# A change to a kernel

A Trainium2 kernel in raw Bass. Each change is traced through the code before it is run; then its result is given, and at the end why.

## The inputs

From the reference program:

~~~python
D_MODEL = 1024
BATCH = 1
SEQ = 256
DEPTH = 1
N_META = 16
EPS = 1e-6
MLA_HEADS = 8
Q_LORA = 384
KV_LORA = 256
QK_NOPE = 64
QK_ROPE = 32
V_DIM = 64
ROPE_BASE = 10000.0
Q_BLOCK = 128
LRU_WIDTH = D_MODEL
LRU_BLOCKS = 8
LRU_BW = LRU_WIDTH // LRU_BLOCKS
CONV_WIDTH = 4
LRU_C = 8.0
N_EXPERTS = 32
TOP_K = 4
D_FF = D_MODEL
SWIGLU_ALPHA = 1.702
SWIGLU_LIMIT = 7.0
EXPERT_BLOCK = 128
OFF_CQ = 0
OFF_CKV = OFF_CQ + Q_LORA
OFF_KR = OFF_CKV + KV_LORA
OFF_RX = OFF_KR + QK_ROPE
OFF_RG = OFF_RX + LRU_WIDTH
OFF_GATE = OFF_RG + LRU_WIDTH
D_IN = OFF_GATE + 2 * D_MODEL
kernel_name = 'hybrid_mla_rglru_moe_meta'
_drawn_inputs = setup_inputs
def setup_inputs(seed: int = 0) -> dict:
    key = jax.random.key(seed)
    ks = jax.random.split(key, 32)
    f32 = jnp.float32
    def nrm(k, shape, scale):
        return jax.random.normal(k, shape, f32) * scale
    def gain(k, shape):
        return 1.0 + 0.01 * jax.random.normal(k, shape, f32)
    L = DEPTH
    a0 = jax.random.uniform(ks[13], (L, LRU_WIDTH), f32, 0.9, 0.999)
    return {
        'x': nrm(ks[0], (BATCH, SEQ, D_MODEL), 1.0),
        'meta_tokens': nrm(ks[1], (N_META, D_MODEL), 1.0),
        'norm_mix_g': gain(ks[2], (L, D_MODEL)),
        'w_in': nrm(ks[3], (L, D_MODEL, D_IN), D_MODEL ** -0.5),
        'b_gate': nrm(ks[4], (L, 2 * D_MODEL), 0.02),
        'q_norm_g': gain(ks[5], (L, Q_LORA)),
        'w_uq': nrm(ks[6], (L, Q_LORA, MLA_HEADS * (QK_NOPE + QK_ROPE)), Q_LORA ** -0.5),
        'kv_norm_g': gain(ks[7], (L, KV_LORA)),
        'w_ukv': nrm(ks[8], (L, KV_LORA, MLA_HEADS * (QK_NOPE + V_DIM)), KV_LORA ** -0.5),
        'w_ao': nrm(ks[9], (L, MLA_HEADS * V_DIM, D_MODEL), (MLA_HEADS * V_DIM) ** -0.5),
        'conv_w': nrm(ks[10], (L, CONV_WIDTH, LRU_WIDTH), CONV_WIDTH ** -0.5),
        'conv_b': nrm(ks[11], (L, LRU_WIDTH), 0.02),
        'w_rg_a': nrm(ks[12], (L, LRU_BLOCKS, LRU_BW, LRU_BW), LRU_BW ** -0.5),
        'b_rg_a': nrm(ks[14], (L, LRU_WIDTH), 0.02),
        'w_rg_x': nrm(ks[15], (L, LRU_BLOCKS, LRU_BW, LRU_BW), LRU_BW ** -0.5),
        'b_rg_x': nrm(ks[16], (L, LRU_WIDTH), 0.02),
        'rg_lambda': jnp.log(a0) - jnp.log1p(-a0),
        'w_ro': nrm(ks[17], (L, LRU_WIDTH, D_MODEL), LRU_WIDTH ** -0.5),
        'w_out': nrm(ks[18], (L, D_MODEL, D_MODEL), D_MODEL ** -0.5),
        'norm_ffn_g': gain(ks[19], (L, D_MODEL)),
        'w_router': nrm(ks[20], (L, D_MODEL, N_EXPERTS), D_MODEL ** -0.5),
        'b_router': nrm(ks[21], (L, N_EXPERTS), 0.01),
        'w_up': nrm(ks[22], (L, N_EXPERTS, D_MODEL, 2 * D_FF), D_MODEL ** -0.5),
        'b_up': nrm(ks[23], (L, N_EXPERTS, 2 * D_FF), 0.02),
        'w_down': nrm(ks[24], (L, N_EXPERTS, D_FF, D_MODEL), D_FF ** -0.5),
        'b_down': nrm(ks[25], (L, N_EXPERTS, D_MODEL), 0.02),
        'norm_final_g': gain(ks[26], (D_MODEL,)),
    }
def setup_inputs(seed=0):
    import zlib
    import numpy as np
    out = dict(_drawn_inputs(seed))
    spreads = {}
    factors = {'b_gate': 3.245,
     'q_norm_g': 4.503,
     'kv_norm_g': 3.686,
     'b_rg_a': 33.802,
     'b_rg_x': 13.977,
     'b_up': 5.218,
     'b_down': 20.99,
     'norm_final_g': 176.431,
     'conv_b': 3.084,
     'norm_ffn_g': 3.097,
     'b_router': 4.33}
    for name, (base, spread) in spreads.items():
        noise = np.random.default_rng([zlib.crc32(name.encode()), seed]).standard_normal(out[name].shape)
        drawn = base * np.exp(spread * noise) if base else spread * noise
        out[name] = __import__('jax').numpy.asarray(drawn.astype(out[name].dtype))
    for name, factor in factors.items():
        out[name] = (out[name] * factor).astype(out[name].dtype)
    return out
~~~

## The kernel

This version passes the check below. Parts that the changes do not touch are left out, as marked.

~~~python
import math
from contextlib import ExitStack
import numpy as np
import concourse.bass as bass
from concourse import mybir
F32 = mybir.dt.float32
I32 = mybir.dt.int32
ALU = mybir.AluOpType
ACT = mybir.ActivationFunctionType
AX_X = mybir.AxisListType.X
P = 128
D = 1024
N_META = 16
SEQ = 256
T = SEQ + N_META
EPS = 1e-6
HEADS = 8
Q_LORA, KV_LORA = 384, 256
NOPE, ROPE, VD = 64, 32, 64
QD = NOPE + ROPE
ROPE_BASE = 10000.0
CONV = 4
LRU_C = 8.0
E = 32
TOP_K = 4
F = 1024
ALPHA, LIMIT = 1.702, 7.0
OFF_CQ = 0
OFF_CKV = OFF_CQ + Q_LORA
OFF_KR = OFF_CKV + KV_LORA
OFF_RX = OFF_KR + ROPE
OFF_RG = OFF_RX + D
OFF_GATE = OFF_RG + D
KT = D // P
QT = Q_LORA // P
KVT = KV_LORA // P
TT = SEQ // P
SCALE = (NOPE + ROPE) ** -0.5
GELU_C = math.sqrt(2.0 / math.pi)
MASKED = -3.0e38
SLOTS = 16
SLOT = 2048
CAP = 64
BLOCKS = SEQ // CAP
UNROLL = 4
PAIRED = (E - 12) // UNROLL
PER_EXPERT = 12
SPAN = 2
HALVED = (0, 4, 5, 10, 11)
UNITS_E = PER_EXPERT // SPAN
NCOL = E * BLOCKS + UNROLL
VEC_ROWS = [("norm_mix_g", 8), ("q_norm_g", 3), ("kv_norm_g", 2), ("b_gate", 16), ("conv_w", 32),
            ("conv_b", 8), ("b_rg_a", 8), ("b_rg_x", 8), ("rg_lambda", 8), ("norm_ffn_g", 8)]
VEC_AT = {}
# ... lines 55 to 58 left out
NVEC = _n
CA = {}
# ... lines 61 to 64 left out
NCA = _n
CB = {}
# ... lines 67 to 70 left out
NCB = _n
def constants():
# ... lines 73 to 83 left out
    a[:, slice(*CA["rot"])] = np.tile(rot, (P // ROPE, 1))
    a[:, slice(*CA["fold"])] = np.tile(np.eye(ROPE, dtype=np.float32), (P // ROPE, 1))
    inv = (np.float32(ROPE_BASE) ** (-np.arange(0, ROPE, 2, dtype=np.float32) / np.float32(ROPE))).astype(np.float32)
    ang = np.arange(T, dtype=np.float32)[:, None] * inv[None, :]
    a[:, slice(*CA["cos"])] = np.tile(np.cos(ang).astype(np.float32).T, (2 * P // ROPE, 1))
    a[:, slice(*CA["sin"])] = np.tile(np.sin(ang).astype(np.float32).T, (2 * P // ROPE, 1))
# ... lines 90 to 96 left out
def mixer_loads():
    loads = [("in", 0, 256), ("in", 256, 256), ("in", 512, 160), ("in", OFF_RX, 256), ("in", OFF_RG, 256),
             ("uq", 0, 384), ("uq", 384, 384), ("ukv", 0, 1024), ("gates", 0, 2)]
    for p in range(1, 4):
        loads += [("in", OFF_RX + 256 * p, 256), ("in", OFF_RG + 256 * p, 256), ("gates", 2 * p, 2)]
    loads += [("in", OFF_GATE + D + 256 * p, 256) for p in range(4)]
    loads += [("ro", 256 * p, 256) for p in range(4)]
    for h in range(2):
        loads += [("in", OFF_GATE + 512 * h, 256), ("in", OFF_GATE + 512 * h + 256, 256), ("ao", 512 * h, 512)]
    loads += [("out", 2 * r, 2) for r in range(4)]
    return loads
LOADS = mixer_loads()
M0 = len(LOADS)
MIX_LANDINGS = [len(range(s, M0, SLOTS)) for s in range(SLOTS)]
def load_width(kind, w):
    return {"in": KT * w, "ro": KT * w, "uq": QT * w, "ukv": KVT * w, "ao": 4 * w, "out": 2 * D, "gates": 4 * P}[kind]
# ... lines 113 to 128 left out
def layer(nc, x_in, xT_in, vec_in, ca_in, cb_in, w_mix,
          norm_ffn_g, w_router, b_router, w_exp, b_up, b_down, norm_final_g, out):
    with ExitStack() as ctx:
        def sb(name, shape, dt=F32):
            return ctx.enter_context(nc.sbuf_tensor(name, shape, dt))
        def sem(name):
            return ctx.enter_context(nc.semaphore(name))
        ring = sb("ring", [P, SLOTS, SLOT])
# ... lines 137 to 139 left out
        WORK = 22944
        SPARE = 32
        work = sb("work", [P, WORK])
        ps = ctx.enter_context(nc.psum_tensor("ps", [P, 8, 512], F32))
        at = [0]
        def view(n, start=None):
            a = at[0] if start is None else start
            if start is None:
                at[0] += n
            assert a + n <= WORK, (a, n)
            return work[:, a:a + n]
# ... lines 151 to 171 left out
        PT = view(2 * 512, cq_at).rearrange("p (b k q) -> p b k q", b=2, k=4)
        PTm = view(2 * P, cq_at + 1024).rearrange("p (b q) -> p b q", b=2)[0:2 * N_META, :, :]
        S = view(2 * 2 * T, gel_at + KT * SEQ + 256).rearrange("p (b h t) -> p b h t", b=2, h=2)
# ... lines 175 to 190 left out
        UNIT = SPAN * SLOT
        LATE = SPARE + 4 * UNIT
# ... lines 193 to 195 left out
        X = view(TT * D, LATE + 2048).rearrange("p (i d) -> p i d", i=TT)
# ... lines 197 to 199 left out
        actT = view(512, LATE + 3584).rearrange("p (j t) -> p j t", j=4)
# ... lines 201 to 206 left out
        actT2 = view(512, LATE + 4736).rearrange("p (j t) -> p j t", j=4)
# ... lines 208 to 230 left out
        def ring_unit(j):
            s = (M0 + SPAN * j) % SLOTS
            return ring[:, s:s + SPAN, :].rearrange("p s n -> p (s n)")
        def spare_unit(j):
            return view(UNIT, SPARE + UNIT * j)
        RING = [ring_unit(j) for j in range(6)] + [spare_unit(0), spare_unit(1), ring_unit(6), ring_unit(7),
                                                   spare_unit(2), spare_unit(3)]
        NR = len(RING)
        assert NR == 2 * UNITS_E and M0 % 4 == 0
        PAIR = [ring[:, (M0 + 4 * j) % SLOTS:(M0 + 4 * j) % SLOTS + 4, :].rearrange("p s n -> p (s n)") for j in range(3)]
# ... lines 241 to 243 left out
        fin = RING[0][:, 0:TT * D].rearrange("p (i d) -> p i d", i=TT)
# ... lines 245 to 252 left out
        def v(name, i):
            c = VEC_AT[name] + i
            return vec[:, c:c + 1]
        sm_n = [0]
        def col(n):
            a = sm_n[0]
            sm_n[0] += n
            assert sm_n[0] <= 160
            return small[:, a:a + n]
# ... lines 262 to 285 left out
        slot_loaded = [sem(f"slot_loaded{s}") for s in range(SLOTS)]
        unit_loaded = [sem(f"unit{r}_loaded") for r in range(2 * UNITS_E)]
        pair_loaded = [sem(f"pair{q}_loaded") for q in range(UNITS_E)]
        weights_used = sem("weights_used")
# ... lines 290 to 332 left out
        f_sumsq, f_std, f_rs, gained, fin_dve, fin_act, out_stored = (
            sem(n) for n in ("f_sumsq", "f_std", "f_rs", "gained", "fin_dve", "fin_act", "out_stored"))
# ... lines 335 to 345 left out
        JOB = {job: n for n, job in enumerate(jobs)}
        UNITS = [(g, b) for g in range(HEADS // 2) for b in range(TT)]
        NU = len(UNITS)
# ... lines 349 to 352 left out
        def nk(b):
            return N_META + P * (b + 1)
        @block.sync
        def _(spe):
# ... lines 357 to 359 left out
            for n, (kind, a, w) in enumerate(LOADS):
                s = n % SLOTS
                if n >= SLOTS:
                    spe.wait_ge(weights_used, n - SLOTS + 1)
                used = load_width(kind, w)
                spe.dma_start(ring[:, s, 0:used], w_mix[n, :, 0:used]).then_inc(slot_loaded[s], 16)
                if n == 5:
                    for k in range(TT):
                        spe.dma_start(X[:, k, :], x_in[0, P * k:P * k + P, :]).then_inc(x_in_s, 16)
            def fetch(n, c):
                r = UNITS_E * (n % 2) + c
                spe.dma_start(RING[r], w_exp[n, c // 2, :, UNIT * (c % 2):UNIT * (c % 2) + UNIT]).then_inc(unit_loaded[r], 16)
            for c in range(6):
                spe.wait_ge(weights_used, M0 - SLOTS + SPAN * (c + 1))
                fetch(0, c)
            spe.wait_ge(proj_done, len(jobs))
# ... lines 376 to 380 left out
            for c in (2, 3):
                spe.wait_ge(weights_used, M0 - SLOTS + SPAN * (c + 5))
                fetch(1, c)
            spe.wait_ge(xn2_ready, TT + 1)
            fetch(1, 4)
            for n in range(2, 8):
                for c in range(UNITS_E):
                    r = UNITS_E * (n % 2) + c
                    used = M0 + PER_EXPERT * (n - 2) + SPAN * c
                    if n < 4 and r in HALVED:
                        for h in range(SPAN):
                            spe.wait_ge(weights_used, used + h + 1)
                            spe.dma_start(RING[r][:, SLOT * h:SLOT * h + SLOT],
                                          w_exp[n, c // 2, :, UNIT * (c % 2) + SLOT * h:UNIT * (c % 2) + SLOT * h + SLOT])\
                               .then_inc(unit_loaded[r], 16)
                    else:
                        spe.wait_ge(weights_used, used + SPAN)
                        fetch(n, c)
            def fetch_pair(it, u, p):
                spe.dma_start(PAIR[3 * (u % 2) + p], w_exp[it * UNROLL + (u + 8), p, :, :])\
                   .then_inc(pair_loaded[3 * (u % 2) + p], 16)
            with spe.Fori(0, PAIRED) as it:
                for u in range(UNROLL):
                    for p in range(3):
                        spe.wait_ge(weights_used, it * (UNROLL * PER_EXPERT) + (M0 + PER_EXPERT * (u + 6) + 4 * (p + 1)))
                        fetch_pair(it, u, p)
            for u in range(2):
                for p in range(3):
                    spe.wait_ge(weights_used, M0 + PER_EXPERT * (E - 6 + u) + 4 * (p + 1))
                    fetch_pair(PAIRED, u, p)
            for n, c in [(E - 2, c) for c in range(4)] + [(E - 1, c) for c in range(4)] + [(E - 2, 4), (E - 2, 5)]:
                spe.wait_ge(weights_used, M0 + PER_EXPERT * (n - 2) + SPAN * (c + 1))
                fetch(n, c)
            for t in range(4):
                spe.wait_ge(weights_used, M0 + PER_EXPERT * (E - 3) + KT + SPAN * (t // 2 + 1))
                spe.dma_start(RING[10 + t // 2][:, SLOT * (t % 2):SLOT * (t % 2) + SLOT],
                              w_exp[E - 1, 2, :, SLOT * t:SLOT * t + SLOT]).then_inc(slot_loaded[8 + t], 16)
            spe.wait_ge(flag_ready, 1)
            over = spe.value_load(flag_i[0:1, 0:1], min_val=0, max_val=1)
            with spe.If(over > 0):
                with spe.Fori(0, BLOCKS - 1) as j:
                    with spe.Fori(0, E) as e:
                        spe.wait_ge(weights_used, j * (E * PER_EXPERT) + e * PER_EXPERT + (M0 + E * PER_EXPERT))
                        for c in range(UNITS_E):
                            spe.dma_start(RING[c], w_exp[e, c // 2, :, UNIT * (c % 2):UNIT * (c % 2) + UNIT])\
                               .then_inc(slot_loaded[c], 16)
                spe.wait_ge(more_done, (BLOCKS - 1) * E + 1)
            spe.wait_ge(gather_done, E)
            spe.dma_start(gfin, norm_final_g.rearrange("(a d) -> a d", a=1).broadcast_to([P, D])).then_inc(gfin_in, 16)
            for i, c, ready, count in ((0, 0, fin_dve, 1), (0, 1, fin_dve, 2), (1, 1, fin_act, 1), (1, 0, fin_dve, 3)):
                spe.wait_ge(ready, count)
                spe.dma_start(out[0, P * i:P * i + P, 512 * c:512 * c + 512], fin[:, i, 512 * c:512 * c + 512])\
                   .then_inc(out_stored, 16)
            spe.wait_ge(out_stored, 16 * 2 * TT)
        @block.tensor
        def _(pe):
            owed = [0]
            def settle(ins):
                if owed[0]:
                    ins.then_inc(weights_used, owed[0])
                    owed[0] = 0
            def slot_of(n):
                return n % SLOTS
            def wait_load(n):
                s = slot_of(n)
                pe.wait_ge(slot_loaded[s], 16 * (n // SLOTS + 1))
            def wslot(n, k):
                return ring[:, slot_of(n), :].rearrange("p (k n) -> p k n", k=k)
# ... lines 449 to 451 left out
            def begin(job):
                n = JOB[job]
                if n >= 3:
                    pe.wait_ge(proj_read, n - 2)
                return n % 3
            def in_cols(c):
                for (kind, a), n in load_at.items():
                    if kind == "in" and a <= c < a + LOADS[n][2]:
                        return n, c - a, LOADS[n][2]
            def project(job, c, width, lo, hi, part=0, last=False):
                n, o, w = in_cols(c)
                wait_load(n)
                b = begin(job)
                wv = ring[:, slot_of(n), 0:KT * w].rearrange("p (k n) -> p k n", k=KT)
                for k in range(KT):
                    ins = nc.tensor.matmul(ps[part:part + width, b, 0:hi - lo], wv[:, k, o:o + width],
                                           xnT[:, k, lo:hi], start=(k == 0), stop=(k == KT - 1))
                    if k == 0:
                        settle(ins)
# ... lines 471 to 473 left out
            def keep_clock(bank, n):
                for _ in range(n):
                    nc.tensor.matmul(ps[:, bank, 0:P], ones, ones, start=True, stop=True)
            def keep_clock_long(bank, cols, n):
                for _ in range(n):
                    nc.tensor.matmul(ps[:, bank, 0:cols.shape[1]], ones, cols, start=True, stop=True)
            pe.wait_ge(consts_set, 1)
            keep_clock(0, 9)
            Q = T // 4
# ... lines 483 to 650 left out
            def branch_begin():
                d = n_out[0]
                n_out[0] += 1
                if d == 0:
                    pe.wait_ge(attn_ready, NU)
                if d >= 2:
                    pe.wait_ge(branch_read, d - 1)
                return (7, 3)[d % 2]
# ... lines 659 to 696 left out
            def turn_h(i, c):
                pe.wait_ge(h_half, 2 * i + c + 1)
                for k in range(4 * c, 4 * c + 4):
                    ins = nc.tensor.transpose(ps[:, 4 + 2 * i + c, P * (k % 4):P * (k % 4) + P],
                                              X[:, i, P * k:P * k + P], ident)
                ins.then_inc(hT_done, 1)
            def router(i):
                pe.wait_ge(hT_ready, i + 1)
                for k in range(KT):
                    if k == 4:
                        pe.wait_ge(hT_ready2, i + 1)
                    q = E * (k % 4)
                    ins = nc.tensor.matmul(ps[q:q + E, 0, 0:P], wr[:, k, :], hT[:, k, :], start=(k < 4), stop=(k >= 4))
                ins.then_inc(logT_done, 1)
            def fold(i):
                pe.wait_ge(logT_ready, i + 1)
                nc.tensor.matmul(ps[:, 1, E * i:E * i + E], logT, pick_e[:, 0:E], start=True, stop=True).then_inc(logits_done, 1)
            pe.wait_ge(proj_read, len(jobs))
            pe.wait_ge(branch_read, 15)
            for i in range(TT):
                for r in range(4):
# ... lines 718 to 730 left out
                    if i == 1:
                        ins.then_inc(weights_used, 1)
                        if r == 2:
                            turn_h(0, 0)
# ... lines 735 to 742 left out
            def up_bias(par):
                for q in range(4):
                    c, b = q % 2, q // 2
                    nc.tensor.matmul(ps[CAP * c:CAP * c + CAP, b, :], sel[E * q:E * q + E, par, :],
                                     bup[E * q:E * q + E, :], start=True, stop=False)
            def seed(i, c):
                return nc.tensor.matmul(ps[:, 4 + 2 * i + c, :], ident, X[:, i, 512 * c:512 * c + 512], start=True, stop=True)
# ... lines 750 to 760 left out
            nc.tensor.matmul(ps[:, 3, 0:E], ones, selm[:, 0, :], start=True, stop=False)
            nc.tensor.matmul(ps[:, 3, 0:E], ones, selm[:, 1, :], start=False, stop=True).then_inc(pos_done, 1)
            pe.wait_ge(sel0_ready, 1)
            pe.wait_ge(logits_read, 1)
            up_bias(0)
            def gather(h, bank):
                for j in range(4):
                    for i in range(TT):
                        ins = nc.tensor.matmul(ps[:, bank, P * j:P * j + P], xn2[:, i, P * (4 * h + j):P * (4 * h + j) + P],
                                               pick[:, i, :, :], start=(i == 0), stop=(i == TT - 1))
                return ins
            def turn_route(bank):
                for i in range(TT):
                    ins = nc.tensor.transpose(ps[:, bank, P * i:P * i + P], gpick[:, i, :], ident)
                return ins
            def scatter(i, rows, turned):
                for c in range(2):
                    ins = nc.tensor.matmul(ps[:, 4 + 2 * i + c, :], turned[CAP * c:CAP * c + CAP, i, :],
                                           rows[CAP * c:CAP * c + CAP, :], start=False, stop=True,
                                           skip_group_check=True)
                return ins
            def up(u, unit_of, at_start, between):
                for k in range(KT):
                    at_start(k)
                    if k % SPAN == 0:
                        wu = unit_of(k // SPAN).rearrange("p (s n) -> p s n", s=SPAN)
                    for q in range(4):
                        c, b = q % 2, q // 2
                        ins = nc.tensor.matmul(ps[CAP * c:CAP * c + CAP, b, :], xeT[:, k, CAP * (u % 2):CAP * (u % 2) + CAP],
                                               wu[:, k % SPAN, 512 * q:512 * q + 512], start=False, stop=(k == KT - 1))
                    ins.then_inc(weights_used, 1)
                    between(k)
                return ins
            def turn_act():
                for h in range(2):
                    for j in range(2 * h, 2 * h + 2):
                        ins = nc.tensor.transpose(ps[:, 3 - h, P * (j - 2 * h):P * (j - 2 * h) + P], hl[:, P * j:P * j + P], ident)
                    ins.then_inc(actT_done, 1)
            def down_step(wd, t, turned, bank):
                wv = wd.rearrange("p (k n) -> p k n", k=2)
                for k in range(2):
                    f = 2 * t + k
                    g, j = f // 4, f % 4
                    for c in range(2):
                        ins = nc.tensor.matmul(ps[CAP * c:CAP * c + CAP, bank, :], turned[:, j, CAP * g:CAP * g + CAP],
                                               wv[:, k, 512 * c:512 * c + 512], start=(f == 0), stop=(f == 7))
                return ins
            def down(n, unit_of):
                for t in range(4):
                    if t < 2:
                        pe.wait_ge(actT_ready, n * 2 + (t + 1))
                    if t % SPAN == 0:
                        wd = unit_of(4 + t // SPAN)
                    ins = down_step(wd[:, SLOT * (t % 2):SLOT * (t % 2) + SLOT], t, actT, 3)
                    ins.then_inc(weights_used, 1)
            def alone(n):
                landings = 1 if n < 2 else 1 + min(n, 8) // 2
                def unit_of(c):
                    r = UNITS_E * (n % 2) + c
                    pe.wait_ge(unit_loaded[r], 16 * (landings + (n >= 2 and r in HALVED)))
                    return RING[r]
                return unit_of
            def paired(it, u):
                def unit_of(c):
                    pe.wait_ge(pair_loaded[3 * (u % 2) + c // 2], it * (16 * UNROLL // 2) + 16 * (u // 2 + 1))
                    return RING[UNITS_E * (u % 2) + c]
                return unit_of
            def even(n, unit_of):
                def at_start(k):
                    if k % 4 == 0:
                        pe.wait_ge(xeT_ready, n + (k // 4 + 1))
                up(0, unit_of, at_start, lambda k: None)
                pe.wait_ge(y_ready, n + 1)
                pe.wait_ge(gpickT_ready, n)
                scatter(0, y, gpickT)
                scatter(1, y, gpickT)
                pe.wait_ge(route_ready, n + 1)
                turn_route(2).then_inc(gpickT_done, 1)
                pe.wait_ge(hidden_read, n + 1)
                up_bias(1)
                pe.wait_ge(gpickT_ready, n + 1)
                pe.wait_ge(act_ready, n + 1)
                turn_act()
                down(n, unit_of)
            def odd(n, unit_of):
                def between(k):
                    if k == 1:
                        pe.wait_ge(y_ready, n + 1)
                        pe.wait_ge(gpickT_ready, n)
                        scatter(0, y, gpickT)
                    if k == 3:
                        scatter(1, y, gpickT)
                    if k == 5:
                        pe.wait_ge(route_ready, n + 1)
                        turn_route(2).then_inc(gpickT_done, 1)
                up(1, unit_of, lambda k: None, between)
                pe.wait_ge(pick_ready, n + 3)
                gather(0, 3).then_inc(gather_done, 1)
                pe.wait_ge(gpickT_ready, n + 1)
                gather(1, 2).then_inc(gather_done, 1)
                pe.wait_ge(hidden_read, n + 1)
                up_bias(0)
                pe.wait_ge(xeT_ready, n + 3)
                pe.wait_ge(act_ready, n + 1)
                turn_act()
                down(n, unit_of)
# ... lines 867 to 871 left out
            def first_start(k):
                if k % 4 == 0:
                    pe.wait_ge(xeT_ready, k // 4 + 1)
            def first_between(k):
                if k == 1:
                    pe.wait_ge(xn2_ready, TT + 1)
                    gather(1, 2).then_inc(gather_done, 1)
                if k == 4:
                    pe.wait_ge(gate_ready, 1)
                    for i in range(TT):
                        ins = nc.tensor.transpose(ps[:, 2, P * i:P * i + P], gate[:, i, 0:P], ident)
                    ins.then_inc(gateT_done, 1)
# ... lines 884 to 886 left out
            for i in range(TT):
                for c in range(2):
                    nc.tensor.matmul(ps[:, 4 + 2 * i + c, :], gpickT[CAP * c:CAP * c + E, i, :], y[CAP * c:CAP * c + E, :],
                                     start=False, stop=True, skip_group_check=True)
            pe.wait_ge(route_ready, 1)
            turn_route(2).then_inc(gpickT_done, 1)
# ... lines 893 to 896 left out
            turn_act()
            down(0, alone(0))
            second = alone(1)
            up(1, second, lambda k: None, lambda k: None)
            pe.wait_ge(y_ready, 2)
# ... lines 902 to 911 left out
            for t in range(4):
                if t < 2:
                    pe.wait_ge(actT_ready, 3 + t)
                if t % SPAN == 0:
                    wd = second(4 + t // SPAN)
                down_step(wd[:, SLOT * (t % 2):SLOT * (t % 2) + SLOT], t, actT, 3).then_inc(weights_used, 1)
                if t == 1:
                    pe.wait_ge(pick_ready, 4)
                    gather(0, 2).then_inc(gather_done, 1)
                if t == 2:
                    pe.wait_ge(xeT_ready, 3)
                    gather(1, 2).then_inc(gather_done, 1)
            for n in range(2, 8, 2):
                even(n, alone(n))
                odd(n + 1, alone(n + 1))
            with pe.Fori(0, PAIRED) as it:
                for u in range(UNROLL):
                    n = it * UNROLL + (u + 8)
                    if u % 2 == 0:
                        even(n, paired(it, u))
                    else:
                        odd(n, paired(it, u))
            even(E - 4, paired(PAIRED, 0))
            odd(E - 3, paired(PAIRED, 1))
            pe.wait_ge(flag_ready, 1)
            over = pe.value_load(flag_i[0:1, 0:1], min_val=0, max_val=1)
            a, z = E - 2, E - 1
            def last_start(k):
                if k % 4 == 0:
                    pe.wait_ge(xeT_ready, a + (k // 4 + 1))
            up(0, alone(a), last_start, lambda k: None)
            pe.wait_ge(y_ready, a + 1)
            pe.wait_ge(gpickT_ready, a)
            scatter(0, y, gpickT)
            scatter(1, y, gpickT)
            pe.wait_ge(route_ready, a + 1)
            turn_route(2).then_inc(gpickT_done, 1)
            pe.wait_ge(hidden_read, a + 1)
            up_bias(1)
            pe.wait_ge(gpickT_ready, a + 1)
            pe.wait_ge(act_ready, a + 1)
            turn_act()
            up(1, alone(z), lambda k: None, lambda k: None)
            pe.wait_ge(gpickT_ready, a + 1)
            pe.wait_ge(actT_ready, 2 * a + 2)
            last_unit = alone(a)
            wd = last_unit(4)
            for t in range(2):
                ins = down_step(wd[:, SLOT * t:SLOT * t + SLOT], t, actT, 3)
            ins.then_inc(weights_used, SPAN)
            pe.wait_ge(act_ready, z + 1)
            for j in range(4):
                ins = nc.tensor.transpose(ps[:, 2, P * j:P * j + P], hl[:, P * j:P * j + P], ident)
            ins.then_inc(actT_done, 2)
            pe.wait_ge(route_ready, z + 1)
            turn_route(0).then_inc(turn2_done, 1)
            wd = last_unit(5)
            for t in range(2):
                ins = down_step(wd[:, SLOT * t:SLOT * t + SLOT], 2 + t, actT, 3)
            ins.then_inc(weights_used, SPAN)
            pe.wait_ge(hidden_read, z + 1)
            pe.wait_ge(actT_ready, 2 * z + 2)
            for t in range(4):
                pe.wait_ge(slot_loaded[8 + t], 16 * MIX_LANDINGS[8 + t] + 16)
                ins = down_step(RING[10 + t // 2][:, SLOT * (t % 2):SLOT * (t % 2) + SLOT], t, actT2, 1)
                if t == 1:
                    pe.wait_ge(y_ready, z + 1)
                    scatter(0, y, gpickT)
            ins.then_inc(weights_used, 2 * SPAN)
            scatter(1, y, gpickT)
            pe.wait_ge(turn2_ready, 1)
            pe.wait_ge(y2_ready, 1)
            for i in range(TT):
                scatter(i, y2, gpickT2).then_inc(last_scat, 1)
            with pe.If(over > 0):
                with pe.Fori(0, BLOCKS - 1) as j:
                    with pe.Fori(0, E) as e:
                        n = j * E + e + E
                        pe.wait_ge(route_ready, n + 1)
                        up_bias(0)
                        gather(0, 3)
                        gather(1, 2).then_inc(gather_done, 1)
                        pe.wait_ge(xeT_ready, n + 1)
                        turn_route(2).then_inc(gpickT_done, 1)
                        def again(c):
                            pe.wait_ge(slot_loaded[c], j * (16 * E) + e * 16 + (16 * MIX_LANDINGS[c] + 16))
                            return RING[c]
                        up(0, again, lambda k: None, lambda k: None)
                        pe.wait_ge(act_ready, n + 1)
# ... lines 1001 to 1007 left out
        def _(act):
# ... lines 1009 to 1096 left out
            def attention_exp(s):
                if s >= NU:
                    return
                b = UNITS[s][1]
                act.wait_ge(rowmax_ready, s + 1)
                for c in range(2):
                    j = 2 * (s % 2) + c
                    ins = nc.scalar.activation(S[:, s % 2, c, 0:nk(b)], S[:, s % 2, c, 0:nk(b)], ACT.Exp, bias=nmx[:, j:j + 1],
                                               accum_out=sm[:, j:j + 1])
                ins.then_inc(exp_done, 1)
# ... lines 1107 to 1126 left out
            def gelu(p):
                act.wait_ge(gelu_arg, p + 1)
                nc.scalar.activation(ug, ug, ACT.Tanh, scale=GELU_C).then_inc(gelu_tanh, 1)
            def decay(p):
                if p == 0:
                    act.wait_ge(hc_ready, 1)
                act.wait_ge(proj_read, JOB[("ra", 2 * p + 1)] + 1)
                for k in range(2):
                    i = 2 * p + k
                    nc.scalar.activation(av[:, k, :], tr[:, k, :], ACT.Exp, bias=hc[:, i:i + 1], scale=hc[:, i:i + 1])
                    nc.scalar.activation(th[:, k, :], tr[:, k, :], ACT.Tanh, bias=nhc[:, i:i + 1],
                                         scale=nhc[:, i:i + 1])
                    ins = nc.scalar.activation(tr[:, k, :], tr[:, k, :], ACT.Exp, bias=hc2[:, i:i + 1],
                                               scale=hc2[:, i:i + 1])
                ins.then_inc(lru_tanh, 1)
            def input_scale(p):
                act.wait_ge(lru_arg, p + 1)
                nc.scalar.activation(th, th, ACT.Sqrt, scale=0.25).then_inc(lru_sqrt, 1)
# ... lines 1145 to 1162 left out
            def read_hT(i):
                act.wait_ge(hT_done, 2 * i + 1)
                nc.scalar.activation(hT[:, 0:4, :], ps[:, 4 + 2 * i, :].rearrange("p (k t) -> p k t", k=4),
                                     ACT.Copy).then_inc(hT_ready, 1)
            def read_logT(i):
                act.wait_ge(logT_done, i + 1)
                nc.scalar.activation(logT, ps[:, 0, 0:P], ACT.Copy).then_inc(logT_ready, 1)
# ... lines 1170 to 1187 left out
            def read_gather(h, bank):
                nc.scalar.activation(xeT[:, 4 * h:4 * h + 4, :], ps[:, bank, :].rearrange("p (j t) -> p j t", j=4),
                                     ACT.Copy).then_inc(xeT_ready, 1)
            def read_route(turned, bank):
                return nc.scalar.activation(turned, ps[:, bank, 0:SEQ].rearrange("p (i t) -> p i t", i=TT), ACT.Copy)
            def read_act(n, turned, banks, o):
                for h in range(2):
                    act.wait_ge(actT_done, n * 2 + (h + 1))
                    nc.scalar.activation(turned[:, 2 * h:2 * h + 2, :],
                                         ps[:, banks[h], o[h]:o[h] + 256].rearrange("p (j t) -> p j t", j=2), ACT.Copy)                      .then_inc(actT_ready, 1)
# ... lines 1198 to 1204 left out
            for c in range(2):
                act.dma_start(y[CAP * c:CAP * c + E, :], b_down[0, :, 512 * c:512 * c + 512]).then_inc(bdn_in, 16)
            act.wait_ge(gather_done, 2)
            read_gather(1, 2)
            act.wait_ge(gateT_done, 1)
            read_route(gpickT, 2).then_inc(y_ready, 1)
            def even(n):
                act.wait_ge(glu_ready, n + 1)
                nc.scalar.activation(sg, hg, ACT.Sigmoid, scale=ALPHA).then_inc(sig_done, 1)
                act.wait_ge(gpickT_done, n + 1)
                read_route(gpickT, 2).then_inc(gpickT_ready, 1)
                read_act(n, actT, (3, 2), (0, 0))
                act.wait_ge(weights_used, n * PER_EXPERT + (M0 + PER_EXPERT))
                nc.scalar.activation(y, ps[:, 3, :], ACT.Copy).then_inc(y_ready, 1)
            def odd(n):
                act.wait_ge(gpickT_done, n + 1)
                read_route(gpickT, 2).then_inc(gpickT_ready, 1)
                act.wait_ge(glu_ready, n + 1)
                nc.scalar.activation(sg, hg, ACT.Sigmoid, scale=ALPHA).then_inc(sig_done, 1)
                for h in range(2):
                    act.wait_ge(gather_done, n + (h + 2))
                    read_gather(h, 3 - h)
                read_act(n, actT, (3, 2), (0, 0))
                act.wait_ge(weights_used, n * PER_EXPERT + (M0 + PER_EXPERT))
                nc.scalar.activation(y, ps[:, 3, :], ACT.Copy).then_inc(y_ready, 1)
            even(0)
# ... lines 1231 to 1235 left out
            for h in range(2):
                act.wait_ge(gather_done, 3 + h)
                read_gather(h, 2)
            act.wait_ge(weights_used, M0 + 2 * PER_EXPERT)
            nc.scalar.activation(y, ps[:, 3, :], ACT.Copy).then_inc(y_ready, 1)
            with act.Fori(0, (E - 4) // UNROLL) as it:
# ... lines 1242 to 1250 left out
            read_route(gpickT, 2).then_inc(gpickT_ready, 1)
            read_act(a, actT, (3, 2), (0, 0))
            act.wait_ge(glu_ready, z + 1)
            nc.scalar.activation(sg, hg, ACT.Sigmoid, scale=ALPHA).then_inc(sig_done, 1)
            read_act(z, actT2, (2, 2), (0, 256))
            act.wait_ge(turn2_done, 1)
            read_route(gpickT2, 0).then_inc(turn2_ready, 1)
            act.wait_ge(weights_used, M0 + E * PER_EXPERT - 2 * SPAN)
            nc.scalar.activation(y, ps[:, 3, :], ACT.Copy).then_inc(y_ready, 1)
            with act.If(over > 0):
                with act.Fori(0, BLOCKS - 1) as j:
                    with act.Fori(0, E) as e:
# ... lines 1263 to 1271 left out
                        nc.scalar.activation(sg, hg, ACT.Sigmoid, scale=ALPHA).then_inc(sig_done, 1)
                        read_act(n, actT, (3, 2), (0, 0))
                        act.wait_ge(weights_used, n * PER_EXPERT + (M0 + PER_EXPERT))
                        nc.scalar.activation(y, ps[:, 3, :], ACT.Copy).then_inc(y_ready, 1)
                act.wait_ge(more_done, (BLOCKS - 1) * E + 1)
            nc.scalar.activation(rs2[:, 0:1], rs2[:, 0:1], ACT.Sqrt)
            act.wait_ge(last_scat, 1)
            nc.scalar.activation(junk.rearrange("p (c n) -> p c n", c=2), ps[:, 4:6, :], ACT.Square,
                                 accum_out=ssf[:, 0:1]).then_inc(f_sumsq, 1)
            act.wait_ge(f_sumsq, 1)
            nc.scalar.activation(rsf[:, 0:1], ssf[:, 0:1], ACT.Sqrt, bias=epsc, scale=1.0 / D).then_inc(f_std, 1)
            act.wait_ge(last_scat, TT)
            act.wait_ge(gained, 1)
            nc.scalar.activation(junk.rearrange("p (c n) -> p c n", c=2), ps[:, 6:8, :], ACT.Square,
                                 accum_out=ssf[:, 1:2]).then_inc(f_sumsq, 1)
            act.wait_ge(f_sumsq, 2)
            nc.scalar.activation(rsf[:, 1:2], ssf[:, 1:2], ACT.Sqrt, bias=epsc, scale=1.0 / D).then_inc(f_std, 1)
            act.wait_ge(f_rs, 2)
            nc.scalar.activation(fin[:, 1, 512:1024], fin[:, 1, 512:1024], ACT.Copy, scale=rsf[:, 1:2]).then_inc(fin_act, 1)
        @block.vector
        def _(dve):
            chain = [0]
            def link(ins):
                chain[0] += 1
                ins.then_inc(dve_chain, 1)
                dve.wait_ge(dve_chain, chain[0])
            V = nc.vector
            V.memset(dummy, 1.0)
            V.memset(epsc, EPS)
            V.memset(ones, 1.0).then_inc(consts_set, 1)
            link(V.memset(spread, 0.0))
            for q in range(4):
                ins = V.memset(spread[32 * q:32 * q + 1, :], 1.0)
            for c in (1, 3):
                dve.wait_ge(xT_in_s[c], 16)
# ... lines 1307 to 1388 left out
            def gelu_arg_of(p):
                dve.wait_ge(proj_read, JOB[("rg", 2 * p + 1)] + 1)
                link(V.tensor_scalar(ug, ug, 0.044715, 1.0, ALU.mult, ALU.add))
                V.tensor_tensor(ug, ug, xg, ALU.mult).then_inc(gelu_arg, 1)
# ... lines 1393 to 1402 left out
            def gelu_end(p):
                dve.wait_ge(gelu_tanh, p + 1)
                V.scalar_tensor_tensor(out=gel[:, 2 * p:2 * p + 2, :], in0=ug, scalar=1.0, in1=xg,
                                       op0=ALU.add, op1=ALU.mult).then_inc(gelu_free, 1)
            def recur_arg(p):
                dve.wait_ge(proj_read, JOB[("ri", 2 * p + 1)] + 1)
                V.scalar_tensor_tensor(out=ti, in0=ti, scalar=1.0, in1=xc, op0=ALU.add, op1=ALU.mult)
                dve.wait_ge(lru_tanh, p + 1)
                V.scalar_tensor_tensor(out=th, in0=tr, scalar=1.0, in1=th, op0=ALU.add, op1=ALU.mult).then_inc(lru_arg, 1)
            def recur(p):
                dve.wait_ge(lru_sqrt, p + 1)
                dve.wait_ge(gelu_free, p + 1)
                link(V.tensor_tensor(ti, ti, th, ALU.mult))
                V.tensor_tensor_scan(tr[:, 0, :], av[:, 0, :], ti[:, 0, :], 0.0, ALU.mult, ALU.add)
                link(V.tensor_tensor_scan(tr[:, 1, :], av[:, 1, :], ti[:, 1, :], 0.0, ALU.mult, ALU.add))
                g2 = gel[:, 2 * p:2 * p + 2, :]
                V.scalar_tensor_tensor(out=g2, in0=g2, scalar=0.5, in1=tr[:, :, N_META:T], op0=ALU.mult, op1=ALU.mult)\
                 .then_inc(recurrence_done, 1)
# ... lines 1421 to 1433 left out
            def softmax_out(s):
                b = UNITS[s][1]
                k = s % 2
                dve.wait_ge(exp_done, s + 1)
                link(V.reciprocal(rsm[:, 2 * k:2 * k + 2], sm[:, 2 * k:2 * k + 2]))
                for c in range(2):
                    j = 2 * k + c
                    V.tensor_scalar(Sm[:, k, N_META * c:N_META * c + N_META], S[:, k, c, 0:N_META], rsm[:, j:j + 1], None, ALU.mult)
                    keys = S[:, k, c, N_META:nk(b)]
                    ins = V.tensor_scalar(keys, keys, rsm[:, j:j + 1], None, ALU.mult)
                ins.then_inc(probs_ready, 1)
            def attention_step(s):
                if s < NU:
                    softmax_in(s)
                if s < NU:
                    softmax_out(s)
            def merge_rec(i):
                dve.wait_ge(proj_read, JOB[("gr", i)] + 1)
                dve.wait_ge(branch_done, i + 1)
                V.scalar_tensor_tensor(out=mT[:, i, :], in0=mT[:, i, :], scalar=1.0, in1=ps[:, (7, 3)[i % 2], 0:SEQ],
                                       op0=ALU.add, op1=ALU.mult).then_inc(branch_read, 1)
            def merge_attn(i):
                dve.wait_ge(proj_read, JOB[("ga", i)] + 1)
                dve.wait_ge(branch_done, KT + i + 1)
                link(V.scalar_tensor_tensor(out=ta[:, i % 4, :], in0=ta[:, i % 4, :], scalar=1.0,
                                            in1=ps[:, (7, 3)[i % 2], 0:SEQ], op0=ALU.add, op1=ALU.mult))
                V.tensor_tensor(mT[:, i, :], mT[:, i, :], ta[:, i % 4, :], ALU.add).then_inc(branch_read, 1)
# ... lines 1461 to 1483 left out
            def pick_tokens(n):
                at_slot = slot_id.rearrange("p (i u t) -> p i u t", i=1, u=2).broadcast_to([P, TT, 2, CAP])
                wanted = posm[:, :, bass.ds(n, 2)].rearrange("p i (u t) -> p i u t", t=1).broadcast_to([P, TT, 2, CAP])
                return V.tensor_tensor(pick, at_slot, wanted, ALU.is_equal)
            def route(n):
                for i in range(TT):
                    ins = V.tensor_scalar(gpick[:, i, :], slot_id, posm[:, i, bass.ds(n, 1)], gate[:, i, bass.ds(n, 1)],
                                          ALU.is_equal, ALU.mult)
                return ins
            def select(n, par):
                return V.tensor_scalar(sel[:, par, :], ones[:, 0:CAP], pick_e[:, bass.ds(n, 1)], None, ALU.mult)
            t8 = top8.rearrange("p (i k) -> p i k", i=TT)
            def logits(i):
                dve.wait_ge(logits_done, i + 1)
                link(V.scalar_tensor_tensor(out=lg[:, i, :], in0=ps[:, 1, E * i:E * i + E], scalar=rs2[:, i:i + 1], in1=brt,
                                            op0=ALU.mult, op1=ALU.add))
                if i == 1:
                    dve.sem_inc(logits_read, 1)
                link(V.max(t8[:, i, :], lgs[:, i, :]))
            def choose(i):
                link(V.match_replace(topless[:, i, :], t8[:, i, :], lgs[:, i, :], MASKED))
                V.tensor_tensor(selm[:, i, :], topless[:, i, TOP_K:], lg[:, i, :], ALU.not_equal).then_inc(mask_ready, 1)
            def normed(i, lo, hi):
                V.scalar_tensor_tensor(out=xn2[:, i, lo:hi], in0=X[:, i, lo:hi], scalar=rs2[:, i:i + 1], in1=gffn[:, lo:hi],
                                       op0=ALU.mult, op1=ALU.mult).then_inc(xn2_ready, 1)
            dve.wait_ge(x_in_s, 16 * TT)
            for i in range(TT):
                if i == 0:
                    dve.wait_ge(out_done, 1)
                else:
                    dve.wait_ge(weights_used, M0)
                for c in range(2):
                    xi = X[:, i, 512 * c:512 * c + 512]
# ... lines 1517 to 1574 left out
            def activation(n, used):
                dve.wait_ge(weights_used, used)
                V.tensor_scalar(hg, ps[:, 0, :], LIMIT, None, ALU.min).then_inc(glu_ready, 1)
                V.tensor_scalar(hl, ps[:, 1, :], LIMIT, -LIMIT, ALU.min, ALU.max).then_inc(hidden_read, 1)
                dve.wait_ge(hidden_read, n + 1)
                V.scalar_tensor_tensor(out=hl, in0=hl, scalar=1.0, in1=hg, op0=ALU.add, op1=ALU.mult)\
                 .then_inc(lin_ready, 1)
                dve.wait_ge(lin_ready, n + 1)
                dve.wait_ge(sig_done, n + 1)
                V.tensor_tensor(hl, hl, sg, ALU.mult).then_inc(act_ready, 1)
            def even(n):
                dve.wait_ge(gather_done, n + 2)
                pick_tokens(n + 2).then_inc(pick_ready, 2)
                dve.wait_ge(gpickT_done, n)
                route(n)
                select(n + 1, 1).then_inc(route_ready, 1)
                activation(n, n * PER_EXPERT + (M0 + KT))
            def odd(n):
                dve.wait_ge(gpickT_done, n)
                route(n)
                select(n + 1, 0).then_inc(route_ready, 1)
                activation(n, n * PER_EXPERT + (M0 + KT))
# ... lines 1597 to 1614 left out
            activation(z, M0 + a * PER_EXPERT + 2 * KT)
            dve.wait_ge(weights_used, M0 + E * PER_EXPERT)
            V.tensor_copy(y2, ps[:, 1, :]).then_inc(y2_ready, 1)
            with dve.If(over > 0):
# ... lines 1619 to 1630 left out
            dve.wait_ge(last_scat, TT)
            V.tensor_tensor(fin[:, 1, 512:1024], ps[:, 7, :], gfin[:, 512:1024], ALU.mult).then_inc(gained, 1)
            dve.wait_ge(f_std, 1)
            V.reciprocal(rsf[:, 0:1], rsf[:, 0:1]).then_inc(f_rs, 1)
            dve.wait_ge(f_rs, 1)
            for c in range(2):
                V.scalar_tensor_tensor(out=fin[:, 0, 512 * c:512 * c + 512], in0=ps[:, 4 + c, :], scalar=rsf[:, 0:1],
                                       in1=gfin[:, 512 * c:512 * c + 512], op0=ALU.mult, op1=ALU.mult).then_inc(fin_dve, 1)
            dve.wait_ge(f_std, 2)
            V.reciprocal(rsf[:, 1:2], rsf[:, 1:2]).then_inc(f_rs, 1)
            dve.wait_ge(f_rs, 2)
            V.scalar_tensor_tensor(out=fin[:, 1, 0:512], in0=ps[:, 6, :], scalar=rsf[:, 1:2],
                                   in1=gfin[:, 0:512], op0=ALU.mult, op1=ALU.mult).then_inc(fin_dve, 1)
_INS = ["x", "xT", "vec", "ca", "cb", "w_mix",
        "norm_ffn_g", "w_router", "b_router", "w_exp", "b_up", "b_down", "norm_final_g"]
def kernel(**inputs):
# ... lines 1647 to 1662 left out
    for name in _INS:
        a = arrays[name]
        feed[f"in_{name}_dram"] = a
        args.append(nc.dram_tensor(f"in_{name}_dram", a.shape, mybir.dt.from_np(a.dtype), kind="ExternalInput").ap())
    args.append(nc.dram_tensor("out_0_dram", (1, SEQ, D), F32, kind="ExternalOutput").ap())
# ... lines 1668 to 1671 left out
~~~

## The check

Each version is built for the chip and then run in the instruction-level simulator with its race detector on. The run must end, and the outputs must be finite and agree with the reference within bounds. A version can fail by a data race, a semaphore race, a deadlock, NaN or inf, wrong values, a read of memory that it has not written, or a refusal by the build. The simulator fills memory that was never written with NaN and refuses most reads of bytes that still belong to an earlier tile.

## Change 1, to the kernel above

~~~diff
--- before.py
+++ after.py
@@ -404,17 +404,23 @@
                     for p in range(3):
                         spe.wait_ge(weights_used, it * (UNROLL * PER_EXPERT) + (M0 + PER_EXPERT * (u + 6) + 4 * (p + 1)))
                         fetch_pair(it, u, p)
-            for u in range(2):
-                for p in range(3):
-                    spe.wait_ge(weights_used, M0 + PER_EXPERT * (E - 6 + u) + 4 * (p + 1))
-                    fetch_pair(PAIRED, u, p)
-            for n, c in [(E - 2, c) for c in range(4)] + [(E - 1, c) for c in range(4)] + [(E - 2, 4), (E - 2, 5)]:
+            for n, c in [(E - 4, c) for c in range(UNITS_E)] + [(E - 3, c) for c in range(UNITS_E)] \
+                    + [(E - 2, c) for c in range(4)] + [(E - 1, c) for c in range(4)]:
                 spe.wait_ge(weights_used, M0 + PER_EXPERT * (n - 2) + SPAN * (c + 1))
                 fetch(n, c)
+            def fetch_part(r, n, t, lo, hi):
+                a = SLOT * (t % 2)
+                return spe.dma_start(RING[r][:, a + lo:a + hi], w_exp[n, 2, :, SLOT * t + lo:SLOT * t + hi])
             for t in range(4):
-                spe.wait_ge(weights_used, M0 + PER_EXPERT * (E - 3) + KT + SPAN * (t // 2 + 1))
-                spe.dma_start(RING[10 + t // 2][:, SLOT * (t % 2):SLOT * (t % 2) + SLOT],
-                              w_exp[E - 1, 2, :, SLOT * t:SLOT * t + SLOT]).then_inc(slot_loaded[8 + t], 16)
+                spe.wait_ge(weights_used, M0 + PER_EXPERT * (E - 4) + KT + t + 1)
+                fetch_part(4 + t // 2, E - 2, t, 0, SLOT).then_inc(slot_loaded[12 + t], 16)
+            for t in range(4):
+                spe.wait_ge(weights_used, M0 + PER_EXPERT * (E - 3) + KT + t + 1)
+                if t < 3:
+                    fetch_part(10 + t // 2, E - 1, t, 0, SLOT).then_inc(slot_loaded[8 + t], 16)
+                else:
+                    fetch_part(11, E - 1, t, 0, SLOT // 2).then_inc(slot_loaded[11], 16)
+                    fetch_part(11, E - 1, t, SLOT // 2, SLOT).then_inc(slot_loaded[7], 16)
             spe.wait_ge(flag_ready, 1)
             over = spe.value_load(flag_i[0:1, 0:1], min_val=0, max_val=1)
             with spe.If(over > 0):
@@ -427,7 +433,7 @@
                 spe.wait_ge(more_done, (BLOCKS - 1) * E + 1)
             spe.wait_ge(gather_done, E)
             spe.dma_start(gfin, norm_final_g.rearrange("(a d) -> a d", a=1).broadcast_to([P, D])).then_inc(gfin_in, 16)
-            for i, c, ready, count in ((0, 0, fin_dve, 1), (0, 1, fin_dve, 2), (1, 1, fin_act, 1), (1, 0, fin_dve, 3)):
+            for i, c, ready, count in ((0, 0, fin_dve, 1), (0, 1, fin_dve, 2), (1, 0, fin_dve, 3)):
                 spe.wait_ge(ready, count)
                 spe.dma_start(out[0, P * i:P * i + P, 512 * c:512 * c + 512], fin[:, i, 512 * c:512 * c + 512])\
                    .then_inc(out_stored, 16)
@@ -931,8 +937,8 @@
                         even(n, paired(it, u))
                     else:
                         odd(n, paired(it, u))
-            even(E - 4, paired(PAIRED, 0))
-            odd(E - 3, paired(PAIRED, 1))
+            even(E - 4, alone(E - 4))
+            odd(E - 3, alone(E - 3))
             pe.wait_ge(flag_ready, 1)
             over = pe.value_load(flag_i[0:1, 0:1], min_val=0, max_val=1)
             a, z = E - 2, E - 1
@@ -954,10 +960,11 @@
             up(1, alone(z), lambda k: None, lambda k: None)
             pe.wait_ge(gpickT_ready, a + 1)
             pe.wait_ge(actT_ready, 2 * a + 2)
-            last_unit = alone(a)
-            wd = last_unit(4)
+            def part(r, t):
+                return RING[r + t // 2][:, SLOT * (t % 2):SLOT * (t % 2) + SLOT]
             for t in range(2):
-                ins = down_step(wd[:, SLOT * t:SLOT * t + SLOT], t, actT, 3)
+                pe.wait_ge(slot_loaded[12 + t], 16 * MIX_LANDINGS[12 + t] + 16)
+                ins = down_step(part(4, t), t, actT, 3)
             ins.then_inc(weights_used, SPAN)
             pe.wait_ge(act_ready, z + 1)
             for j in range(4):
@@ -965,18 +972,24 @@
             ins.then_inc(actT_done, 2)
             pe.wait_ge(route_ready, z + 1)
             turn_route(0).then_inc(turn2_done, 1)
-            wd = last_unit(5)
-            for t in range(2):
-                ins = down_step(wd[:, SLOT * t:SLOT * t + SLOT], 2 + t, actT, 3)
+            for t in range(2, 4):
+                pe.wait_ge(slot_loaded[12 + t], 16 * MIX_LANDINGS[12 + t] + 16)
+                ins = down_step(part(4, t), t, actT, 3)
             ins.then_inc(weights_used, SPAN)
             pe.wait_ge(hidden_read, z + 1)
             pe.wait_ge(actT_ready, 2 * z + 2)
-            for t in range(4):
+            for t in range(3):
                 pe.wait_ge(slot_loaded[8 + t], 16 * MIX_LANDINGS[8 + t] + 16)
-                ins = down_step(RING[10 + t // 2][:, SLOT * (t % 2):SLOT * (t % 2) + SLOT], t, actT2, 1)
-                if t == 1:
+                down_step(part(10, t), t, actT2, 1)
+                if t == 0:
                     pe.wait_ge(y_ready, z + 1)
                     scatter(0, y, gpickT)
+            wv = part(10, 3).rearrange("p (k n) -> p k n", k=2)
+            for k, s in ((0, 11), (1, 7)):
+                pe.wait_ge(slot_loaded[s], 16 * MIX_LANDINGS[s] + 16)
+                for c in range(2):
+                    ins = nc.tensor.matmul(ps[CAP * c:CAP * c + CAP, 1, :], actT2[:, 2 + k, CAP:2 * CAP],
+                                           wv[:, k, 512 * c:512 * c + 512], start=False, stop=(k == 1))
             ins.then_inc(weights_used, 2 * SPAN)
             scatter(1, y, gpickT)
             pe.wait_ge(turn2_ready, 1)
@@ -1288,6 +1301,8 @@
             nc.scalar.activation(rsf[:, 1:2], ssf[:, 1:2], ACT.Sqrt, bias=epsc, scale=1.0 / D).then_inc(f_std, 1)
             act.wait_ge(f_rs, 2)
             nc.scalar.activation(fin[:, 1, 512:1024], fin[:, 1, 512:1024], ACT.Copy, scale=rsf[:, 1:2]).then_inc(fin_act, 1)
+            act.wait_ge(fin_act, 1)
+            act.dma_start(out[0, P:2 * P, 512:1024], fin[:, 1, 512:1024]).then_inc(out_stored, 16)
         @block.vector
         def _(dve):
             chain = [0]
~~~

### Trace

1. Hunks in the diff's order.
 - Sync tail: the two `fetch_pair(PAIRED, u, p)` rounds for experts 28 and 29 go. They become `fetch` calls into RING[0..11] on `unit_loaded[r]`. Expert 30's units 4 and 5 arrive as quarters t=0..3 on `slot_loaded[12+t]`. Expert 31's arrive on `slot_loaded[8+t]`, and the last one is split over `slot_loaded[11]` and `slot_loaded[7]`.
 - Sync end: the (1,1) output store goes.
 - PE: experts 28 and 29 use `alone(...)` in place of `paired(...)`.
 - PE: expert 30's down takes `part(4, t)` behind `slot_loaded[12+t]`.
 - PE: expert 31's down does t=0..2, then two explicit k steps into bank 1. `scatter(0, y, gpickT)` moves to t==0.
 - ACT: a wait on `fin_act` and one `dma_start` of `fin[:, 1, 512:1024]` on `out_stored`.

2. Constants. LOADS has 9 + 9 + 4 + 4 + 6 + 4 = 36 entries, so M0 = 36. MIX_LANDINGS is 3 for slots 0..3 and 2 for slots 4..15. PAIRED = (32-12)//4 = 5, so the loop covers experts 8..27. RING[0..5] are ring slots 4/5, 6/7, 8/9, 10/11, 12/13, 14/15. RING[6], [7], [10] and [11] are the spare units, and RING[8], [9] are slots 0/1 and 2/3.

3. Do the new fetches overwrite weights still in use? For (28, c) the wait is `M0 + PER_EXPERT * (n - 2) + SPAN * (c + 1)` = 36 + 312 + 2(c+1), which is expert 26's steps through unit c. For c=0 that is 350, reached after k=1 of expert 26. For (29, 5) it is 36 + 324 + 12 = 372, all of expert 27. For (30, 0) it is 36 + 336 + 2 = 374, expert 28's first unit consumed. `weights_used` is attached to the matmuls, and matmuls complete in program order, so the overwrite side is ordered.

4. Quarters of expert 30: the wait is 36 + 336 + 8 + t + 1, so 381 for t=0 and 384 for t=3. Expert 28's down step t raises the count to exactly that, and `down` reads half t%2 of RING[4 + t//2]. Expert 31's wait is 36 + 348 + 8 + t + 1, from 393 to 396, against expert 29's down on RING[10] and RING[11]. Both are ordered.

5. Now the reader side: how many landings does each `unit_loaded[r]` have when `alone` waits? Take r=1, which is not in HALVED. Expert 0 lands first (16), expert 2 second (32), expert 4 third (48), expert 6 fourth (64). Experts 8..27 use `pair_loaded`. Expert 28 is now the fifth (80) and expert 30 the sixth (96).

6. What does the code wait for? `landings = 1 if n < 2 else 1 + min(n, 8) // 2`. For n=2 this is 2, for n=6 it is 4, and for n=28 it is 1 + 8//2 = 5, so 80, which is right. For n=30 it is again 1 + 8//2 = 5, so 80. The expression is not edited. Before the change expert 30 itself made the fifth landing; now expert 28 does.

7. HALVED units for the same question, r=0: expert 0 gives 16, expert 2 gives two halves (48), experts 4 and 6 bring it to 80, expert 28 to 96, expert 30 to 112. The wait for n=30 is 16 * (5 + 1) = 96, again met by expert 28.
 For the odd side, r=6: experts 1, 3, 5, 7 give 64, 29 gives 80, 31 gives 96. `alone(31)` waits for 16 * (1 + 8//2) = 80, already met by expert 29.

8. Is expert 30's load ordered before its use some other way? PE runs `up(0, alone(a), last_start, ...)`. `last_start` waits on `xeT_ready`, which ACT raises after gathers, and ACT does not wait on unit loads. The DMA's completion goes only to `unit_loaded[r]`; sync issues it and waits on no load semaphore afterwards. The later `slot_loaded[12+t]` waits come after the up matmuls and belong to other transfers. The Trainium skill's DMA page on bandwidth and descriptors says completion is not FIFO per issuing engine, and that only the completion semaphore's full count shows the data has landed. Nothing orders the write of RING[0..3] by fetch(30, c) with the matmuls of expert 30 reading those bytes. The same holds for RING[6..9] and expert 31.

9. Could the waits of experts 28 and 29 be at fault themselves? For r=0, n=28 wants 96, and expert 30's load for r=0 is issued only after `weights_used` 374, past that wait. So the reading of 28 is sound and no mixed increments meet it.

10. `slot_loaded` reuse: 8..10, 11, 7 and 12..15 each stood at 32 after the mixer, and the waits are 48. The overflow branch uses `slot_loaded[c]` for c in 0..5 only. No clash there.

11. Expert 31's split step: t=3 gives f = 6, 7, so g=1 and j = 2, 3. `actT2[:, 2 + k, CAP:2 * CAP]` is the same slice. start=False and stop on k=1 match `down_step`. k=0 takes columns 0..1023 of the quarter, the half on `slot_loaded[11]`; k=1 takes the half on `slot_loaded[7]`. The `weights_used` totals are unchanged at 36 + 384 = 420.

12. Scatter at t==0: `y_ready` z+1 comes from ACT after `weights_used` reaches 36 + 384 - 4 = 416, which expert 30's second SPAN increment delivers before this point. No cycle forms.

13. Output: sync stores three pieces and ACT one, so `out_stored` reaches 64, the count that sync waits for. ACT waits for its own `fin_act` before the store. This is an HBM store on an HWDGE queue and is legal.

14. Weighing: the new pieces in steps 10 to 13 hold. The landing count in steps 6 to 8 is one short for experts 30 and 31 on every schedule, leaving eight units read with no ordering after their DMA write. Stale weights would be finite and could also give wrong values, but the race detector should meet the unordered DMA write and matmul read first. The forecast is a data race on the ring at expert 30's up projection.

Verdict before the run: it fails with a data race (chance of passing: 3 in 100).

### Result

The version failed with a data race.

~~~text
RaceCondition: Single-core race (core 0)
READ(ring) without proper synchronization with prior op WRITE(ring) that updates unit0_loaded to 112, but this READ only waited on unit0_loaded >= 96. The prior op is SDMA packets on HWDGE queue of SP (qSPDynamicHW) engines 0,1,2,3,4,5,6,7,8,9,10,11,12,13,14,15 (#166 on engine 0).
Prior Instruction I-359 :  SP DMACopy wait:S[weights_used]>=374 out=[dt.float32@ring_set+8192:[[32768, 128], [1, 4096]]] in=[dt.float32@in_w_exp_dram_set+94371840:[[8192, 128], [1, 4096]]] queue=qSPDynamicHW mode=Copy oob_is_err=True cce_op=AluOpType.bypass single_packet=False ant_dge_precooked=True  update:S[unit0_loaded]+=16
Current Instruction I-2670 :  PE Matmult wait:S[unit0_loaded]>=96 out=[dt.float32@ps_set:[[4096, 64], [1, 512]]] in=[dt.float32@ring_set+8192:[[32768, 128], [1, 512]], dt.float32@work_set+21152:[[22944, 128], [1, 64]]] start_tensor_calc=False stop_tensor_calc=False tile_size=(128, 64) tile_position=(0, 0) 
~~~

## Trying a fix

Steps 6 and 7 found it: the message's wait for `unit0_loaded` >= 96 is met by expert 28, while expert 30's write makes 112. A repair can count a sixth landing for experts 30 and 31; `landings` inside `alone` covers all eight units in one line.

~~~diff
--- before.py
+++ after.py
@@ -821,5 +821,5 @@
                     ins.then_inc(weights_used, 1)
             def alone(n):
-                landings = 1 if n < 2 else 1 + min(n, 8) // 2
+                landings = 1 if n < 2 else 1 + min(n, 8) // 2 + (n >= E - 2)
                 def unit_of(c):
                     r = UNITS_E * (n % 2) + c
~~~

Expert 30 now waits for 112 on unit 0 and 96 on an unhalved unit, and expert 31 for 96 on units 6 to 9. Each equals the sum of the printed fetches, while experts 28 and 29 keep their counts. The sync waits before those fetches need only earlier experts' steps, so no cycle should form. The risk left is a second fault hidden in the new quarters, the split last step or the store from ACT; by the counts they agree. Chance of passing: 90 in 100.

The patched version passed the check.

The run confirms the repair: the sixth landing cures the race by supplying the missing order and no more. It gives up no part of the change, and the only overlap lost is the unsafe one; the patched version was not run on a chip. "Each equals the sum of the printed fetches" is false for units 6 and 7, where expert 1's fetches stand in left-out lines. The terms for units 1 to 3 and 6 to 9 were not tested apart.

## Why change 1 failed

The deciding rule is in the Trainium skill's DMA page: only the full completion count shows that a transfer has landed. A wait for a count that earlier transfers already reach does not order the reader after a later transfer. Before the change experts 28 and 29 took their weights behind `pair_loaded`, so on units 0 to 3 and 6 to 9 the landing after expert 6's or 7's was expert 30's or 31's own. A chip would be exposed too, since the matmul could read expert 28's old weights; this was not run.

The trace in hindsight. The forecast of a data race at expert 30's up projection was right. Steps 6 to 8 decided it, and they hold: step 7's counts for the halved unit and step 3's issue count agree with the message. Step 7's count for r=6 rests on expert 1's fetch in left-out lines. The failing run showed unit 0 only. The patched version keeps the quarter loads, the split last step, the moved scatter and the ACT store, and the check raised no complaint about what steps 10 to 13 had cleared.

To carry over. When a change moves transfers from one load semaphore to another, recount every landing on the receiving semaphore, and test each later wait formula, above all a clamped one, against the new total for each reader.
